# A change to a kernel

A Trainium2 kernel in raw Bass. Each change is traced through the code before it is run; then its result is given, and at the end why.

## The inputs

From the reference program:

~~~python
D_MODEL = 1024
BATCH = 1
SEQ = 1024
DEPTH = 1
MIX_WIDTH = D_MODEL
PLE_DIM = 256
DA_WIDTH = MIX_WIDTH // 2
DA_HEADS = 4
DA_V_DIM = DA_WIDTH // DA_HEADS
DA_HEAD_DIM = DA_V_DIM // 2
ROT_DIM = DA_HEAD_DIM // 4
ROPE_THETA = 500000.0
Q_BLOCK = 128
HG_WIDTH = MIX_WIDTH - DA_WIDTH
HG_HEADS = 4
HG_KEY_DIM = HG_WIDTH // HG_HEADS
HG_VAL_DIM = HG_WIDTH // HG_HEADS
CHUNK = 64
D_FF = 2816
CONV_WIDTH = 3
EPS = 1e-6
IN_SPLIT_SIZES = (
    DA_HEADS * 2 * DA_HEAD_DIM,
    DA_HEADS * 2 * DA_HEAD_DIM,
    DA_HEADS * DA_V_DIM,
    HG_HEADS * HG_KEY_DIM,
    HG_HEADS * HG_KEY_DIM,
    HG_HEADS * HG_KEY_DIM,
    HG_HEADS * HG_VAL_DIM,
    HG_HEADS * HG_VAL_DIM,
)
IN_COLS = sum(IN_SPLIT_SIZES)
IN_SPLIT_POINTS = tuple(int(c) for c in np.cumsum(IN_SPLIT_SIZES)[:-1])
HEAD_DIM = 64
CONV_HEADS = 4
ATTN_HEADS = 8
SGU_HEADS = 4
CONV_W = CONV_HEADS * HEAD_DIM
ATTN_W = ATTN_HEADS * HEAD_DIM
SGU_W = SGU_HEADS * HEAD_DIM
D_MIX = CONV_W + ATTN_W + SGU_W
def setup_inputs(seed=0):
    out = dict(first_inputs(seed))
    for name, value in second_inputs(seed + 1).items():
        if name != "x":
            out[name + "_2"] = value
    return out
def setup_inputs(seed=0):
    import zlib
    import numpy as np
    out = dict(_drawn_inputs(seed))
    spreads = {}
    factors = {'lam_q1': 64.0,
     'hg_lb_gamma': 3.104,
     'ffn_conv_b': 5.149,
     'norm_ple_g': 6.537,
     'q_norm_g_2': 5.144,
     'k_norm_g_2': 7.132,
     'sgu_norm_g_2': 6.376,
     'sgu_b_2': 4.696,
     'norm3_g_2': 36.358}
    for name, (base, spread) in spreads.items():
        noise = np.random.default_rng([zlib.crc32(name.encode()), seed]).standard_normal(out[name].shape)
        drawn = base * np.exp(spread * noise) if base else spread * noise
        out[name] = jnp.asarray(drawn.astype(out[name].dtype))
    for name, factor in factors.items():
        out[name] = (out[name] * factor).astype(out[name].dtype)
    return out
~~~

## The kernel

This version passes the check below. Parts that the changes do not touch are left out, as marked.

~~~python
from contextlib import ExitStack
import numpy as np
import concourse.bass as bass
from concourse import mybir
F32 = mybir.dt.float32
F32R = mybir.dt.float32r
I32 = mybir.dt.int32
ALU = mybir.AluOpType
ACT = mybir.ActivationFunctionType
AX_X = mybir.AxisListType.X
P = 128
T = 1024
HALF = 512
KT = 8
FT = 22
# ... lines 16 to 20 left out
HEADS = 4
LEVELS = 7
# ... lines 23 to 28 left out
for _name, _n in (("norm_mix", 8), ("norm_ffn", 8), ("norm_ple", 8), ("final", 8), ("norm1", 8),
                  ("norm2", 8), ("norm3", 8), ("conv_w0", FT), ("conv_w1", FT), ("conv_w2", FT),
# ... lines 31 to 60 left out
U_SU = U_CV1 + 3
U_OUT2 = U_SU + 2
U_F1 = []
U_F2 = []
_u = U_OUT2 + KT
# ... lines 66 to 84 left out
F_FF = F_MIX + KT
F_MIX2 = F_FF + FT
F_FF2 = F_MIX2 + KT
Q_MIX, Q_FFN, Q_PLE, Q_1, Q_2, Q_3 = range(0, 6 * KT, KT)
# ... lines 89 to 96 left out
def filling(u0, n, slots, nk=KT, first=0, end=None):
    steps = [(u, hf, k) for u in range(u0, u0 + n) for hf in range(2) for k in range(nk)][first:end]
# ... lines 99 to 113 left out
def bass_two_blocks(nc, io):
    ctx = ExitStack()
    with ctx:
        def at(name, cols, off, dt=F32, parts=P):
            shape = [parts, *cols] if isinstance(cols, tuple) else [parts, cols]
            return nc.alloc_sbuf_tensor_at(name, shape, dt, offset=SBUF_BASE + off)
        def sem(name):
            return ctx.enter_context(nc.semaphore(name))
        KB = 1024
        a_hi = at("a_hi", (KT, T), 0, F32R)
        a_lo = at("a_lo", (KT, T), 32 * KB, F32R)
        b_hi = at("b_hi", (KT, T), 64 * KB, F32R)
        b_lo = at("b_lo", (KT, T), 96 * KB, F32R)
        x = at("x", (KT, T), 128 * KB)
        mix = at("mix", (KT, T), 128 * KB)
# ... lines 129 to 132 left out
        TMP = 188 * KB
        pad_a = at("pad_a", (2, 1032), TMP)
        sq = at("sq", (2, 1032), TMP)
        c_buf = at("c_buf", T, TMP + 8256)
        ss = at("ss", T, TMP + 8256 + 4096)
        CST = TMP + 8256 + 8192
# ... lines 139 to 151 left out
        S0 = 64 * KB
# ... lines 153 to 156 left out
        dqs = [[at(f"dqs{m}_even", T, (152 + 4 * m) * KB, F32R) for m in range(2)],
               [at(f"dqs{m}_odd", T, TMP + 8256 + 4096 * m, F32R) for m in range(2)]]
        dkk = [[at(f"dkk{m}_even", T, S0 + (53 + 4 * m) * KB, F32R) for m in range(2)],
               [at(f"dkk{m}_odd", T, TMP + 4096 * m, F32R) for m in range(2)]]
# ... lines 161 to 175 left out
        hq = [at("hq_even", T, S0), at("hq_odd", T, TMP)]
        hz = [[at("hzf_even", T, S0 + 4 * KB), at("hzb_even", T, S0 + 8 * KB)],
              [at("hzf_odd", T, TMP + 4 * KB), at("hzb_odd", T, TMP + 8256 + 4096)]]
# ... lines 179 to 188 left out
        hmask = at("hmask", (LEVELS, P), TMP + 8256, I32)
        def decays(l):
            if l == 0:
                return hf_, 0
            return hdec, 2 * (T - (T >> (l - 1)))
        def strided(tile, first, *dims):
            whole = tile[:, :, :] if len(tile.shape) == 3 else tile[:, :]
            return bass.AP(tensor=whole.tensor, offset=first, ap=[whole.ap[0], *dims])
        def halves(tile, l, first, n):
            hs = 1 << l
            return strided(tile, first, [2 * hs, n // (2 * hs)], [T + hs, 2], [1, hs])
        sk = [at("sk_even", (2, T), S0), at("sk_odd", (2, T), 128 * KB)]
        sv = at("sv", T, S0 + 8 * KB)
        svt = at("svt", (KT, P), S0 + 12 * KB)
        sb = at("sb", (4, HALF), S0 + 16 * KB)
        sa = at("sa", (4, HALF), S0 + 24 * KB)
        srem = at("srem", (2, T + 8), S0 + 32 * KB)
        sw = at("sw", (4, HALF), S0 + 41 * KB)
        swt = at("swt", (4, HALF), S0 + 49 * KB)
        past = at("past", T, TMP)
        ctri = at("ctri", P, TMP + 4 * KB)
# ... lines 210 to 216 stand in the diff
        gmask = at("gmask", P, S0 + 35 * KB)
        p_raw = at("p_raw", (PT, T), S0 + 56 * KB)
        emb = [at(f"emb{k}", T, S0 + (4 * k if k < 6 else 8 + 4 * k) * KB) for k in range(KT)]
        fsq = at("fsq", (2, T), S0 + 40 * KB)
        fss = at("fss", (2, T), S0 + 48 * KB)
        ps = ctx.enter_context(nc.psum_tensor("ps", [P, 8, HALF], F32))
        def banks(a, n=2):
            return ps[:, a:a + n, :].rearrange("p a b -> p (a b)")
        x_back = nc.dram_tensor("x_back", (P, KT, T), F32, kind="Internal").ap()
        rope = nc.dram_tensor("rope", (3, 8, T), F32, kind="Internal").ap()
        param_in = sem("param_in")
        w_in = [sem(f"w_in{s}") for s in range(2)]
        w_hi_done = sem("w_hi_done")
        w_split = sem("w_split")
        acc_full = sem("acc_full")
        acc_free = sem("acc_free")
        x_in = [sem(f"x_in{k}") for k in range(KT)]
        x_out = sem("x_out")
# ... lines 235 to 276 left out
        mix_ready = sem("mix_ready")
# ... lines 278 to 309 left out
        gs_mm = sem("gs_mm")
        conv_done = sem("conv_done")
        act_done = sem("act_done")
        f_hi = sem("f_hi")
        f_lo = sem("f_lo")
# ... lines 315 to 326 left out
        g_done = sem("g_done")
# ... lines 328 to 333 left out
        def _(sp_):
# ... lines 335 to 384 left out
            def weights(name, u0, n, cols=(T, T), first=0):
# ... lines 386 to 391 left out
                with sp_.Fori(first, n // 2, 1) as i:
# ... lines 393 to 395 left out
            weights("w_mix", U_DA, U_OUT, first=(3 * HEADS + 4) // 2)
# ... lines 397 to 411 left out
            weights("w_mix2", U_SB, U_OUT2 - U_SB)
            weights("w_out2", U_OUT2, KT)
# ... lines 414 to 422 left out
        def _(pool):
# ... lines 424 to 430 left out
            def split(u0, n, cols=(T, T)):
                def one_unit(u, s, turn, first):
                    if not first:
                        pool.wait_ge(w_in[s], 16 * (turn + 1))
# ... lines 435 to 438 left out
                    nc.gpsimd.tensor_tensor(w_lo[:, s, 0:cols[s]], w_raw[:, s, 0:cols[s]],
                                            w_hi[:, s, 0:cols[s]].bitcast(F32), ALU.subtract).then_inc(w_split, 1)
# ... lines 441 to 461 left out
        def _(pe):
            mm = nc.tensor.matmul
            def k_step(u, hf, k, s, hi, lo, nk, bank=None, free=None):
                bank = hf if bank is None else bank
                if k == 0 and hf == 0:
                    pe.wait_ge(w_split, u + 1)
                if k == 0 and free is not None:
                    pe.wait_ge(acc_free, free)
                elif k == 0 and bank == hf and not (isinstance(u, int) and half_no(u, hf) <= 2):
                    pe.wait_ge(acc_free, half_no(u, hf) - 2)
                cols = slice(hf * HALF, hf * HALF + HALF)
                wh, wl = w_hi[:, s, k * P:(k + 1) * P], w_lo[:, s, k * P:(k + 1) * P]
                mm(ps[:, bank, :], wh, hi[:, k, cols], start=(k == 0), stop=False)
                mm(ps[:, bank, :], wh, lo[:, k, cols], start=False, stop=False)
                last = mm(ps[:, bank, :], wl, hi[:, k, cols], start=False, stop=(k == nk - 1))
                if k == nk - 1:
                    last.then_inc(acc_full, 1)
                return last
            def gemm_half(u, hf, s, hi, lo, nk, wait_k=None, first=0, end=None):
                for k in range(first, nk if end is None else end):
                    if wait_k:
                        wait_k(k)
                    k_step(u, hf, k, s, hi, lo, nk)
            def fill(slot):
                for u, hf, k in slot:
                    k_step(u, hf, k, u % 2, a_hi, a_lo, KT)
            def fill_out(slot):
                for u, hf, k in slot:
                    if u == U_OUT and hf == 0:
                        pe.wait_ge(f_lo, F_MIX + k + 1)
                    j = u - U_OUT
                    if k == 0 and j == 1:
                        pe.wait_ge(mix_ready, 2 * HEADS - 1)
                    free = half_no(u, hf) - (4 if 0 < j < 7 else 2)
                    k_step(u, hf, k, u % 2, a_hi, a_lo, HEADS, out_bank(j, hf), free)
            def gated_half(u, hf, k):
# ... lines 498 to 505 left out
                last = mm(ps[:, hf, :], wl, mg_hi[k][:, cols], start=False, stop=(k == HEADS - 1))
                if k == HEADS - 1:
                    last.then_inc(acc_full, 1)
            def gemm(u, s, hi, lo, nk, wait_k=None):
                gemm_half(u, 0, s, hi, lo, nk, wait_k)
                gemm_half(u, 1, s, hi, lo, nk)
            def gemm_loop(u0, n, hi, lo, nk, wait_k=None, first=0):
                with pe.Fori(first, n // 2, 1) as i:
                    for s in range(2):
                        gemm(u0 + 2 * i + s, s, hi, lo, nk, wait_k if s == 0 else None)
            def down_loop(u0, n, f):
                for hf in range(2):
                    for k in range(n - 1):
                        if hf == 0:
                            pe.wait_ge(f_lo, f - n + k + 1)
                        k_step(u0, hf, k, 0, b_hi, b_lo, n)
                pe.wait_ge(f_lo, f)
                for hf in range(2):
                    k_step(u0, hf, n - 1, 0, b_hi, b_lo, n)
                for hf in range(2):
                    for k in range(n):
                        k_step(u0 + 1, hf, k, 1, b_hi, b_lo, n, 2 + hf)
                gemm_loop(u0, KT, b_hi, b_lo, n, first=1)
            def st_sums(src, rhs, ncol, first=0, more=False):
                for c in range(KT):
                    last = mm(ps[:, 7, first + c * ncol:first + (c + 1) * ncol], src[:, c * P:(c + 1) * P],
                              rhs, start=True, stop=True)
                if not more:
                    last.then_inc(st_sum, 1)
            def st_bcast(n, ncol, bank, first=0, more=False):
                pe.wait_ge(st_inv, n + 1)
                rows_ = P // ncol
                for c in range(KT):
                    for j in range(ncol):
                        at_ = first + ncol * c + j
                        lhs = sm[:, 3, at_:at_ + 1].to_broadcast([P, rows_])
                        last = mm(ps[rows_ * j:rows_ * (j + 1), bank + c // 4, (c % 4) * P:(c % 4 + 1) * P],
                                  lhs, ident[:, :], start=True, stop=True)
                if not more:
                    last.then_inc(st_bc, 1)
            def transposes(src, bank, done):
                for c in range(KT):
                    last = nc.tensor.transpose(ps[:, bank + c // 4, (c % 4) * P:(c % 4 + 1) * P],
                                               src[:, c * P:(c + 1) * P], ident[:, :])
                last.then_inc(done, 1)
            def normed_unit(n, q0, u0, ss_count):
                gemm_half(u0, 0, 0, a_hi, a_lo, KT, lambda k: pe.wait_ge(h_lo, q0 + k + 1))
                pe.wait_ge(ss_ready, ss_count)
                st_sums(ss, one, 1)
                gemm_half(u0, 1, 0, a_hi, a_lo, KT)
# ... lines 556 to 561 left out
            for k in range(KT):
                pe.wait_ge(h_lo, k + 1)
                for u in range(2):
                    for hf in range(2):
                        k_step(u, hf, k, u, a_hi, a_lo, KT, 2 * u + hf)
            pe.wait_ge(ss_ready, KT)
            st_sums(ss, one, 1)
            for k in range(2):
                k_step(2, 0, k, 0, a_hi, a_lo, KT, 4)
            st_bcast(N_MIX, 1, 5)
            for k in range(2, KT):
                k_step(2, 0, k, 0, a_hi, a_lo, KT, 4)
            def scores(h, qt, m):
# ... lines 575 to 581 left out
                for hf in range(2):
                    last = mm(ps[:, 2 + 2 * m + hf, :], dqz[m][:, t], dkl[h % 2][:, hf * HALF:(hf + 1) * HALF],
                              start=False, stop=True)
                last.then_inc(scored, 1)
            def turn_weights(h, qt, r):
# ... lines 587 to 590 left out
                for c in range(4):
                    last = nc.tensor.transpose(ps[:, 6, c * P:(c + 1) * P],
                                               de0[:, g % 2, (4 * r + c) * P:(4 * r + c + 1) * P],
                                               ident[:, :])
                last.then_inc(w_tr, 1)
            def weigh(h, qt):
# ... lines 597 to 599 left out
                for c in range(KT):
                    if c % 4 == 0:
                        pe.wait_ge(wt_ready, 2 * g + c // 4 + 1)
                    last = mm(ps[:, 7, (qt % 4) * P:(qt % 4 + 1) * P], dvt[:, c, :],
                              dwt[:, c // 4, (c % 4) * P:(c % 4 + 1) * P], start=(c == 0),
                              stop=(c == KT - 1))
                last.then_inc(o_mm, 1)
# ... lines 607 to 610 left out
            gemm_half(U_DA + 2, 1, (U_DA + 2) % 2, a_hi, a_lo, KT)
# ... lines 612 to 614 left out
            for t in (1, 0):
                for hf in range(2):
                    last = mm(ps[:, 2 + 2 * t + hf, :], swapm[:, :], dq[0][:, t, hf * HALF:(hf + 1) * HALF],
                              start=True, stop=True)
                last.then_inc(swapped, 1)
            pe.wait_ge(qk_ready, 1)
            values_turned(0)
            for h in range(HEADS):
# ... lines 623 to 627 left out
                for qt in range(KT):
# ... lines 629 to 644 left out
                    if qt == 1 and h:
                        pe.wait_ge(mix_ready, h)
# ... lines 647 to 657 left out
            for h in range(HEADS):
# ... lines 659 to 661 left out
                gemm_half(u + 3, 0, (u + 3) % 2, a_hi, a_lo, KT)
                pe.wait_ge(o_sq, HEADS + h)
                st_sums(hkd_flat if h else ang, one, 1)
                gemm_half(u + 3, 1, (u + 3) % 2, a_hi, a_lo, KT)
                gemm_half(u + 4, 0, (u + 4) % 2, a_hi, a_lo, KT)
# ... lines 667 to 670 left out
                for c in range(KT):
                    last = mm(ps[:, 4 + c // 4, (c % 4) * P:(c % 4 + 1) * P], hatt[:, c * P:(c + 1) * P],
                              hq[h % 2][:, c * P:(c + 1) * P], start=True, stop=True)
                last.then_inc(lvl_mm, 1)
                gemm_half(u + 4, 1, (u + 4) % 2, a_hi, a_lo, KT)
                pe.wait_ge(q_first, h + 1)
                pe.wait_ge(v_ready, HEADS + h + 1)
                for l in range(LEVELS):
                    for g in range(2):
# ... lines 680 to 684 left out
                        for c in range(4 * g, 4 * g + 4):
                            last = mm(ps[:, (4, 2)[l % 2] + g, (c % 4) * P:(c % 4 + 1) * P],
                                      hkd[:, c, :], halves(hqd, l, c * P, P), start=True,
                                      stop=True)
                        last.then_inc(lvl_mm, 1)
                        add(slots[i])
                pe.wait_ge(decayed, 14 * h + 14)
                for d in range(2):
# ... lines 693 to 702 left out
                    for c in range(KT):
                        last = mm(ps[:, 4 + c // 4, (c % 4) * P:(c % 4 + 1) * P], hkd[:, c, :],
                                  hvt[:, c, :], start=True, stop=True)
                    last.then_inc(kv_mm, 1)
                    add(slots[2 * LEVELS + 2 * d + 1])
                pe.wait_ge(state_ready, 2 * h + 2)
                pe.wait_ge(mix_ready, HEADS + h)
                if h + 1 == HEADS:
                    pe.wait_ge(acc_free, half_no(U_OUT + 5, 1))
                for c in range(KT):
# ... lines 713 to 718 left out
                    for n, (lhs, rhs) in enumerate(parts):
                        last = mm(ps[:, 6 + c // 4, (c % 4) * P:(c % 4 + 1) * P], lhs, rhs,
                                  start=(n == 0), stop=(n == len(parts) - 1))
                last.then_inc(ho_mm, 1)
            tail = out_tail()
            fill_out(tail[0])
            pe.wait_ge(o_sq, 2 * HEADS)
            st_sums(hkd_flat, one, 1)
            fill_out(tail[1])
            st_bcast(N_HG + HEADS - 1, 1, 4)
            fill_out(tail[2])
            pe.wait_ge(f_lo, F_MIX + KT - 1)
            for hf in range(2):
                for k in range(HEADS - 1):
                    gated_half(U_OUTH, hf, k)
            pe.wait_ge(f_lo, F_MIX + KT)
            for hf in range(2):
                gated_half(U_OUTH, hf, HEADS - 1)
            for u in range(U_OUTH + 1, U_OUTH + KT):
# ... lines 738 to 748 stand in the diff
                    normed_unit(N_FFN, Q_FFN, U_GU[0], Q_FFN + KT)
                    gemm(U_GU[0] + 1, 1, a_hi, a_lo, KT)
                    gemm_loop(U_GU[0], 2 * n, a_hi, a_lo, KT, first=1)
                else:
                    gemm_loop(U_GU[gi], 2 * n, a_hi, a_lo, KT)
                f += n
                down_loop(U_DN[gi], n, f)
            def embedding(n, q0, u0, turn):
                per = KT // NE
                for v in range(NE):
                    u = u0 + v
                    pe.wait_ge(w_split, u + 1)
                    for t in range(per):
                        for hf in range(2):
                            e = 2 * (per * v + t) + hf
                            if e >= 3:
                                pe.wait_ge(e_out, 2 * KT * turn + e - 2)
                            elif turn:
                                pe.wait_ge(e_out, 2 * KT)
                            c = slice(hf * HALF, (hf + 1) * HALF)
                            for k in range(PT):
                                if e == 0:
                                    pe.wait_ge(p_lo, 2 * turn + k + 1)
                                w = slice((PT * t + k) * P, (PT * t + k + 1) * P)
                                out = ps[:, 2 + e % 3, :]
                                mm(out, w_hi[:, u % 2, w], b_hi[:, 6 + k, c], start=(k == 0), stop=False)
                                mm(out, w_hi[:, u % 2, w], b_lo[:, 6 + k, c], start=False, stop=False)
                                last = mm(out, w_lo[:, u % 2, w], b_hi[:, 6 + k, c], start=False,
                                          stop=(k == PT - 1))
                            if t < per - 1 or hf == 0:
                                last.then_inc(e_mm, 1)
                    last.then_inc(acc_full, 2)
# ... lines 781 to 785 left out
                gemm_loop(u0 + NE, KT, a_hi, a_lo, KT)
            embedding(N_PLE, Q_PLE, U_PLE, 0)
            gemm_half(U_SB, 0, 0, a_hi, a_lo, KT, lambda k: pe.wait_ge(h_lo, Q_1 + k + 1))
# ... lines 789 to 791 left out
            gemm_half(U_SB, 1, 0, a_hi, a_lo, KT)
            st_bcast(N_1, 1, 5)
            for c in range(KT):
                last = mm(ps[:, 2 + c // 4, (c % 4) * P:(c % 4 + 1) * P], sm[:, 0, c:c + 1].to_broadcast([P, P]),
                          ident[:, :], start=True, stop=True)
            last.then_inc(st_bc, 1)
# ... lines 798 to 806 left out
            def turn(p, n, hh):
# ... lines 808 to 811 left out
                for b in range(w // P):
                    last = nc.tensor.transpose(ps[:, 6, b * P:(b + 1) * P],
                                               sw[:, 2 * (s % 2) + hh, b * P:(b + 1) * P], ident[:, :])
                last.then_inc(sw_tr, 1)
            def values(p, n):
# ... lines 817 to 821 left out
                for b in range(w // P):
                    for hh in range(2):
                        r = slice(64 * hh, 64 * hh + 64)
                        last = mm(ps[r, 7, (j % 4) * P:(j % 4 + 1) * P], svt[:, k0 // P + b, r],
                                  swt[:, 2 * (s % 2) + hh, b * P:(b + 1) * P], start=(masked and b == 0),
                                  stop=((j < 4 or not masked) and b == w // P - 1), skip_group_check=True)
                last.then_inc(so_mm, 2)
            gemm(U_SB + 1, 1, a_hi, a_lo, KT)
            for p in range(HEADS):
                u = U_SB + 3 * p
                gemm_half(u + 2, 0, (u + 2) % 2, a_hi, a_lo, KT)
# ... lines 833 to 841 left out
                gemm_half(u + 2, 1, (u + 2) % 2, a_hi, a_lo, KT, end=3)
                st_bcast(N_QK + p, 2, 4, 0, True)
                st_bcast(N_QK + p, 2, 2, 16)
                gemm_half(u + 2, 1, (u + 2) % 2, a_hi, a_lo, KT, first=3)
# ... lines 846 to 851 left out
                for n in range(NSEG + 2):
# ... lines 853 to 858 left out
                    for hh in range(2):
                        if 1 <= n <= NSEG:
                            turn(p, n - 1, hh)
                        if n <= NSEG:
                            fill(slots[2 * n + hh])
            def proj(u, hf):
                gemm_half(u, hf, u % 2, a_hi, a_lo, KT)
# ... lines 866 to 868 left out
            def gate_mix(j):
                pe.wait_ge(gt_ready, 2)
                if j:
                    pe.wait_ge(g_done, 2)
                for hh in range(2):
                    for c in range(KT):
                        last = mm(ps[:, 4 + 2 * hh + c // 4, (c % 4) * P:(c % 4 + 1) * P], gvt[:, j, c, :],
                                  gw[:, 2 * j + hh, :], start=True, stop=True)
                last.then_inc(gs_mm, 1)
            for j in range(2):
                gemm(U_SV + j, (U_SV + j) % 2, a_hi, a_lo, KT)
            proj(U_CV1, 0)
            pe.wait_ge(so_out, 2 * HEADS)
            pe.wait_ge(g_sq, 2)
            st_sums(c_buf, blk2, 2, 0, True)
            st_sums(ss, blk2, 2, 16)
            proj(U_CV1, 1)
            proj(U_CV1 + 1, 0)
            st_bcast(N_SG, 2, 4, 0, True)
            st_bcast(N_SG, 2, 2, 16)
            proj(U_CV1 + 1, 1)
            gate_transposes(0, 6)
            proj(U_CV1 + 2, 0)
            gate_transposes(1, 2)
            proj(U_CV1 + 2, 1)
            pe.wait_ge(gw_ready, 1)
            gate_mix(0)
# ... lines 896 to 902 stand in the diff
                    normed_unit(N_2, Q_2, U_F1[0], Q_2 + KT)
                    gemm(U_F1[0] + 1, 1, a_hi, a_lo, KT)
                    gemm_loop(U_F1[0], n, a_hi, a_lo, KT, first=1)
                else:
                    gemm_loop(U_F1[gi], n, a_hi, a_lo, KT)
                f += n
                down_loop(U_F2[gi], n, f)
            embedding(N_3, Q_3, U_PLE2, 1)
        @block.vector
        def _(dve):
            tt = nc.vector.tensor_tensor
            ts = nc.vector.tensor_scalar
            stt = nc.vector.scalar_tensor_tensor
            steps = [0]
            def step(ins):
                ins.then_inc(dve_step, 1)
                steps[0] += 1
                dve.wait_ge(dve_step, steps[0])
# ... lines 921 to 924 left out
            def leave(u, dst, first=0, bank=0):
                for hf in range(2):
                    dve.wait_ge(acc_full, half_no(u, hf))
                    tt(dst[:, first + hf * HALF:first + (hf + 1) * HALF], ps[:, bank + hf, :],
                       rstd[:, hf * HALF:(hf + 1) * HALF], ALU.mult).then_inc(acc_free, 1)
            def leave_half(u, hf, dst, bank=None):
                dve.wait_ge(acc_full, half_no(u, hf))
                tt(dst[:, hf * HALF:(hf + 1) * HALF], ps[:, hf if bank is None else bank, :], rstd[:, hf * HALF:(hf + 1) * HALF],
                   ALU.mult).then_inc(acc_free, 1)
            def evict(slot, u0, dsts):
                for u, hf in finished(slot):
                    leave_half(u, hf, dsts[u - u0])
            def prep(q, k, gain, xk):
                dve.wait_ge(h_hi, q + k + 1)
                stt(a_lo[:, k, :], xk, gain, a_hi[:, k, :].bitcast(F32), ALU.mult,
                    ALU.subtract).then_inc(h_lo, 1)
# ... lines 941 to 966 left out
            step(tt(dcol("g0", 0, 8), col("gamma0", 0, 8), dcol("lb", 0, 8), ALU.subtract))
            tt(dcol("g1", 0, 8), col("gamma1", 0, 8), dcol("lb", 0, 8), ALU.subtract).then_inc(g_ready, 1)
            def table(n, off):
# ... lines 970 to 972 left out
                step(ts(w, w, MAGIC, None, ALU.subtract))
# ... lines 974 to 988 left out
            step(stt(dcol("neg_lam"), dcol("lame", 1), LAMBDA_INIT, dcol("lame", 0), ALU.subtract,
                     ALU.subtract))
# ... lines 991 to 996 left out
            for k in range(KT):
                dve.wait_ge(x_in[k], 16)
                dve.wait_ge(h_hi, k + 1)
                stt(a_lo[:, k, :], x[:, k, :], col("norm_mix", k), a_hi[:, k, :].bitcast(F32), ALU.mult,
                    ALU.subtract).then_inc(h_lo, 1)
# ... lines 1002 to 1006 left out
            leave(U_DA, dq[0][:, 1, :])
            leave(U_DA + 1, dq[0][:, 0, :], 0, 2)
            leave_half(U_DA + 2, 0, dv[:, :], 4)
            dve.wait_ge(cs_in, 128)
            leave_half(U_DA + 2, 1, dv[:, :])
# ... lines 1012 to 1044 left out
            def low(h, t, m):
# ... lines 1046 to 1048 left out
                ins = tt(dkl[h % 2][r, :] if t else dqs[h % 2][m][o, :], dq[h % 2][r, t, :], hi, ALU.subtract)
                if m:
                    ins.then_inc(qk_low, 1)
            def da_norm(h, bank):
                dve.wait_ge(st_bc, N_DA + h + 1)
                stt(mix[:, h, :], mix[:, h, :], dcol("subln"), banks(bank), ALU.mult,
                    ALU.mult).then_inc(mix_ready, 1)
# ... lines 1056 to 1101 left out
            def hg_norm(h, bank):
                dve.wait_ge(st_bc, N_HG + h + 1)
                step(stt(mix[:, HEADS + h, :], mix[:, HEADS + h, :], col("hgn"), banks(bank), ALU.mult,
                         ALU.mult))
                dve.wait_ge(silu_done, h + 1)
                tt(mix[:, HEADS + h, :], mix[:, HEADS + h, :], hg[:, :], ALU.mult).then_inc(mix_ready, 1)
            def mix_low(k, lo, hi):
                dve.wait_ge(f_hi, F_MIX + k + 1)
                tt(lo, mix[:, k, :], hi.bitcast(F32), ALU.subtract).then_inc(f_lo, 1)
# ... lines 1111 to 1116 left out
            for h in range(HEADS):
# ... lines 1118 to 1128 left out
                def decay_pairs(l):
                    src, first = decays(l)
                    dst, to = decays(l + 1)
                    n = T >> (l + 1)
                    step(tt(strided(dst, to, [n, 2], [1, n]), strided(src, first, [2 * n, 2], [2, n]),
                            strided(src, first + 1, [2 * n, 2], [2, n]), ALU.mult))
# ... lines 1135 to 1143 left out
                leave_half(u + 3, 0, hv[:, :])
# ... lines 1145 to 1150 left out
                leave_half(u + 3, 1, hv[:, :])
                if h == 0:
                    da_norm(HEADS - 1, 6)
                else:
                    hg_norm(h - 1, 6)
                    dve.wait_ge(mix_ready, HEADS + h)
                leave_half(u + 4, 0, hg[:, :])
# ... lines 1158 to 1161 left out
                leave_half(u + 4, 1, hg[:, :])
                dve.wait_ge(q_first, h + 1)
                def decay(l, g):
                    hs, n = 1 << l, HALF >> (l + 1)
                    src, first = decays(l)
                    nb = T >> l
                    at_ = first + g * (nb // 2)
# ... lines 1169 to 1197 left out
                for d in range(2):
                    n = 2 * h + d
                    dve.wait_ge(kv_mm, n + 1)
                    far, first = decays(LEVELS)
                    order = range(KT) if d == 0 else range(KT - 1, -1, -1)
                    order = list(order)
                    for a, c in zip(order[:-1], order[1:]):
                        kv = ps[:, 4 + a // 4, (a % 4) * P:(a % 4 + 1) * P]
                        dst = hk[:, d, c * P:(c + 1) * P]
                        if a == order[0]:
                            ins = nc.vector.tensor_copy(dst, kv)
                        else:
                            ins = stt(dst, hk[:, d, a * P:(a + 1) * P],
                                      far[:, first + KT * d + a:first + KT * d + a + 1], kv, ALU.mult, ALU.add)
                        if c == order[-1]:
                            ins.then_inc(state_ready, 1)
                        else:
                            step(ins)
                    if d == 0:
                        leaves(slots[2 * LEVELS + 1] + slots[2 * LEVELS + 2])
                leaves(slots[2 * LEVELS + 3])
            tail = out_tail()
            add_part(tail[0])
            st_inverse(N_HG + HEADS - 1, 8, 1.0 / P)
            add_part(tail[1])
# ... lines 1223 to 1242 stand in the diff
                    add_to_x(u0 + k, k)
                    dve.wait_ge(acc_free, half_no(u0 + k, 1))
                    prep(q, k, col(gain, k), x[:, k, :])
            def down(u0, last, q=0, gain=None, turn=0):
                if not last:
                    add_to_x(u0, 0)
                    add_to_x(u0 + 1, 1, bank=2)
                    with dve.Fori(2, KT, 1) as i:
                        for hf in range(2):
                            dve.wait_ge(acc_full, half_no(u0 + i, hf))
                            xk = x[:, bass.ds(i, 1), hf * HALF:(hf + 1) * HALF].rearrange("p a b -> p (a b)")
                            tt(xk, ps[:, hf, :], xk, ALU.add).then_inc(acc_free, 1)
                    return
                add_to_x(u0, 0)
                step(nc.vector.memset(ss[:, :], 0.0))
                for k in range(KT):
                    if k:
                        add_to_x(u0 + k, k, bank=2 if k == 1 else 0)
                    dve.wait_ge(acc_free, half_no(u0 + k, 1))
                    prep(q, k, col(gain, k), x[:, k, :])
                    if 1 <= k <= PT:
                        split_embedding(turn, k - 1)
# ... lines 1265 to 1276 left out
            def hidden_tile(u, s, f, fi):
                if not (isinstance(fi, int) and fi < 2):
                    dve.wait_ge(f_lo, f - 1)
                leave(u, pad_a[:, s, :], 1)
# ... lines 1281 to 1290 left out
                leave(u + 1, pad_a[:, s, :], 1)
# ... lines 1292 to 1294 left out
            def remainder(f, s, j, first):
                dve.wait_ge(f_hi, f + 1)
                lo = b_lo[:, bass.ds(j, 1), :].rearrange("p a b -> p (a b)")
                hi = b_hi[:, bass.ds(j, 1), :].rearrange("p a b -> p (a b)").bitcast(F32)
                tt(lo, pad_a[:, s, first:first + T], hi, ALU.subtract).then_inc(f_lo, 1)
            def split_embedding(turn, k):
                dve.wait_ge(p_hi, 2 * turn + k + 1)
                tt(b_lo[:, 6 + k, :], p_raw[:, k, :], b_hi[:, 6 + k, :].bitcast(F32),
                   ALU.subtract).then_inc(p_lo, 1)
# ... lines 1304 to 1317 left out
            def final_low(k):
                dve.wait_ge(h_hi, Q_1 + k + 1)
                stt(a_lo[:, k, :], x[:, k, :], dcol("fin_n1", k), a_hi[:, k, :].bitcast(F32), ALU.mult,
                    ALU.subtract).then_inc(h_lo, 1)
# ... lines 1322 to 1325 left out
            def embedding(u0, turn, rs):
                if turn == 0:
                    step(nc.vector.memset(fss[:, :, :], 0.0))
                dve.wait_ge(rstd_ready, rs)
                dve.wait_ge(ss_ready, Q_PLE + KT if turn == 0 else Q_3 + KT)
                dve.wait_ge(e_out, 2 * KT * (turn + 1))
                for k in range(KT):
                    leave(u0 + NE + k, pad_a[:, 0, :])
                    for hf in range(2):
                        c = slice(hf * HALF, (hf + 1) * HALF)
                        dve.wait_ge(pg_sig, 2 * (KT * turn + k) + hf + 1)
# ... lines 1337 to 1343 left out
                    dve.wait_ge(x_done, KT * turn + k + 1)
                    if turn == 0:
# ... lines 1346 to 1365 left out
            leave(U_SB, sk[0][:, 0, :])
# ... lines 1367 to 1370 left out
            def remains(p, n, hh):
# ... lines 1372 to 1377 left out
                first = 1.0 if masked else srem[:, hh, top:top + 1]
                also = past[:, T - w:T] if masked else past[:, 0:w]
                nc.vector.tensor_tensor_scan(srem[:, hh, top - w:top][:, ::-1],
                                             sb[:, 2 * (s % 2) + hh, 0:w][:, ::-1], also[:, ::-1], first,
# ... lines 1382 to 1397 left out
            leave(U_SB + 1, sk[0][:, 1, :])
            for p in range(HEADS):
                u = U_SB + 3 * p
                n = N_QK + p
                leave_half(u + 2, 0, sv[:, :])
                st_inverse(n, 32, 1.0 / 64)
                dve.wait_ge(st_bc, n + 1)
                for t, gain in enumerate((dcol("qn"), col("kn"))):
                    stt(sk[p % 2][:, t, :], sk[p % 2][:, t, :], gain, banks(4 - 2 * t), ALU.mult,
                        ALU.mult).then_inc(qk2_ready, 1)
                leave_half(u + 2, 1, sv[:, :])
# ... lines 1409 to 1422 left out
            def short_conv(j):
# ... lines 1424 to 1428 left out
                tt(mix[:, j, :], cc[:, 0, :], cc[:, 2, :], ALU.mult).then_inc(mix_ready, 1)
                dve.wait_ge(mix_ready, 2 * HEADS + j + 1)
            def gate_bias(j):
                dve.wait_ge(gs_mm, j + 1)
                for hh in range(2):
                    r = slice(64 * hh, 64 * hh + 64)
                    tt(chunks(mix[r, 6 + j, :], P), banks(4 + 2 * hh)[r, :].rearrange("p (n t) -> p n t", t=P),
                       gb[r, j, :].rearrange("p (o t) -> p o t", o=1).to_broadcast([64, KT, P]),
                       ALU.add).then_inc(g_done, 1)
            def gate(j):
                dve.wait_ge(g_done, 2 * j + 2)
                dve.wait_ge(gelu_done, j + 3)
                tt(mix[:, 6 + j, :], mix[:, 6 + j, :], gu[:, j, :], ALU.mult).then_inc(mix_ready, 1)
            dve.wait_ge(so_out, 2 * HEADS)
            step(nc.vector.memset(cp[:, 0:2], 0.0))
            leave(U_SV, gv[:, 0, :])
            short_conv(0)
            leave(U_SV + 1, gv[:, 1, :])
            leave(U_CV1, cc[:, 0, :])
            st_inverse(N_SG, 32, 1.0 / 64)
            leave_half(U_CV1 + 1, 0, cc[:, 1, :])
            dve.wait_ge(gate_in, 48)
            tt(gw[:, :, :], gw[:, :, :], gmask[:, :].rearrange("p (o t) -> p o t", o=1)
               .to_broadcast([P, 4, P]), ALU.mult).then_inc(gw_ready, 1)
            dve.wait_ge(st_bc, N_SG + 1)
            for j in range(2):
                stt(gv[:, j, :], gv[:, j, :], col("sgu_g", j), banks(4 - 2 * j), ALU.mult,
                    ALU.mult).then_inc(gn_ready, 1)
            leave_half(U_CV1 + 1, 1, cc[:, 1, :])
            leave(U_CV1 + 2, cc[:, 2, :])
            gate_bias(0)
            short_conv(1)
# ... lines 1461 to 1469 stand in the diff
            def hidden2(u, s, f, fi):
                if not (isinstance(fi, int) and fi < 2):
                    dve.wait_ge(f_lo, f - 1)
                if not (isinstance(fi, int) and fi < 1):
                    dve.wait_ge(fx_ready, FT + fi)
                leave(u, c_buf[:, :])
                dve.wait_ge(acc_free, half_no(u, 1))
                stt(pad_a[:, s, 0:T], c_buf[:, :], 0.0, c_buf[:, :], ALU.max, ALU.mult).then_inc(fx_ready, 1)
                dve.wait_ge(fx_ready, FT + fi + 1)
            fi = 0
            for gi, n in enumerate(GROUPS2):
                def pair2(i):
                    for s in range(2):
                        t = fi + 2 * i + s
                        hidden2(U_F1[gi] + 2 * i + s, s, F_FF2 + t, t)
                        remainder(F_FF2 + t, s, 2 * i + s, 0)
                if gi == 0:
                    pair2(0)
# ... lines 1488 to 1494 left out
        def _(act):
            def av(out, in_, f, **kw):
                return nc.scalar.activation(out, in_, f, **kw)
# ... lines 1498 to 1509 left out
            def prep(q, k, gain, xk):
                av(a_hi[:, k, :], xk, ACT.Copy, scale=gain).then_inc(h_hi, 1)
# ... lines 1512 to 1517 left out
            def keep_rstd(bc):
                act.wait_ge(st_bc, bc)
                av(rstd[:, :], banks(5), ACT.Copy).then_inc(rstd_ready, 1)
# ... lines 1521 to 1526 left out
            for k in range(KT):
                act.wait_ge(x_in[k], 16)
                prep(Q_MIX, k, col("norm_mix", k), x[:, k, :])
                if k < 2:
                    act.wait_ge(w_in[k], 16)
                    av(w_hi[:, k, :], w_raw[:, k, :], ACT.Copy).then_inc(w_hi_done, 1)
# ... lines 1533 to 1551 left out
            def turned(h, qt, r):
# ... lines 1553 to 1556 left out
                av(dwt[:, r, :], ps[:, 6, :], ACT.Copy).then_inc(wt_ready, 1)
                if r == 1 and qt in (3, 7):
                    act.wait_ge(o_mm, g + 1)
                    hf = qt // 4
                    av(mix[:, h, hf * HALF:(hf + 1) * HALF], ps[:, 7, :], ACT.Copy).then_inc(o_out, 1)
            def high_q(h, m):
                act.wait_ge(qk_ready, 2 * h + 2)
                r = slice(64 * m, 64 * m + 64)
                ins = av(dqs[h % 2][m][r, :], dq[h % 2][r, 0, :], ACT.Copy)
                if m:
                    ins.then_inc(qk_high, 1)
            def high_k(h, m):
                act.wait_ge(qk_ready, 2 * h + 1)
                r, o = slice(64 * m, 64 * m + 64), slice(64 * (1 - m), 64 * (1 - m) + 64)
                av(dkk[h % 2][m][o, :], dq[h % 2][r, 1, :], ACT.Copy)
                ins = av(dkk[h % 2][m][r, :], dq[h % 2][r, 1, :], ACT.Copy)
                if m:
                    ins.then_inc(qk_high, 1)
            def value_rows(h):
# ... lines 1576 to 1578 left out
                av(dvt[:, :, :], banks(4).rearrange("p (c e) -> p c e", c=KT), ACT.Copy).then_inc(v_ready, 1)
# ... lines 1580 to 1583 left out
            for h in range(HEADS):
# ... lines 1585 to 1604 left out
                av(ang[:, :], mix[:, h, :], ACT.Square).then_inc(o_sq, 1)
            act.dma_start(hmask[:, :, :], io["hmask"]).then_inc(hmask_in, 16)
            def mix_high(k, hi):
                act.wait_ge(mix_ready, k + 1)
                act.wait_ge(acc_full, half_no(U_OUT - 1, 1))
                av(hi, mix[:, k, :], ACT.Copy).then_inc(f_hi, 1)
            for h in range(HEADS):
# ... lines 1612 to 1619 left out
                av(hvt[:, :, :], banks(2).rearrange("p (c e) -> p c e", c=KT), ACT.Copy).then_inc(v_ready, 1)
                for l in range(LEVELS):
                    for g in range(2):
# ... lines 1623 to 1626 left out
                        hs = 1 << l
                        av(hkd_flat[:, g * HALF:(g + 1) * HALF].rearrange("p (n h t) -> p n h t", h=2, t=hs),
                           halves(hk, l, g * HALF, HALF), ACT.Copy).then_inc(k_joined, 1)
                        i = 2 * l + g
                        if h + 1 == HEADS and i < HEADS:
                            mix_high(i, a_hi[:, i, :])
                        elif h + 1 == HEADS and 6 <= i <= 8:
                            mix_high(i - 2, mg_hi[i - 6][:, :])
                for d in range(2):
                    act.wait_ge(kd_tr, 2 * h + d + 1)
                    if d:
                        act.wait_ge(kv_mm, 2 * h + 1)
                    av(hkd[:, :, :], banks(2).rearrange("p (c e) -> p c e", c=KT),
                       ACT.Copy).then_inc(kdt_ready, 1)
                act.wait_ge(acc_free, half_no(u + 4, 1))
                av(hg[:, :], hg[:, :], ACT.Silu).then_inc(silu_done, 1)
                act.wait_ge(ho_mm, h + 1)
                av(mix[:, HEADS + h, :], banks(6), ACT.Copy).then_inc(ho_out, 1)
# ... lines 1645 to 1656 stand in the diff
                    act.wait_ge(acc_free, half_no(u0 + k, 1))
                    prep(q, k, col(gain, k), x[:, k, :])
            def high(f, s, j, first, fx):
                until(fx_ready, fx)
                av(b_hi[:, bass.ds(j, 1), :].rearrange("p a b -> p (a b)"), pad_a[:, s, first:first + T],
                   ACT.Copy).then_inc(f_hi, 1)
            def round_embedding(turn):
                act.wait_ge(p_in, 16 * (turn + 1))
                for k in range(PT):
                    av(b_hi[:, 6 + k, :], p_raw[:, k, :], ACT.Copy).then_inc(p_hi, 1)
            mix_high(KT - 1, mg_hi[3][:, :])
            preps(Q_FFN, U_OUTH, "norm_ffn")
            st_sqrt(N_FFN, 8)
            keep_rstd(N_FFN + 1)
            fi = 0
            for gi, n in enumerate(GROUPS1):
                with act.Fori(0, n // 2, 1) as i:
                    for s in range(2):
# ... lines 1675 to 1681 left out
            def final_high(k):
                av(a_hi[:, k, :], x[:, k, :], ACT.Copy, scale=dcol("fin_n1", k)).then_inc(h_hi, 1)
            def embedding(u0, turn, n):
                for e in range(2 * KT):
# ... lines 1686 to 1691 left out
                    else:
                        act.wait_ge(e_mm, (KT - 1) * (2 * turn + e // KT) + e % KT + 1)
                    ins = av(emb[k][:, c], ps[:, 2 + e % 3, :], ACT.Copy)
                    ins.then_inc(e_out, 1)
                    if e % KT == KT - 1:
                        act.wait_ge(e_out, 2 * KT * turn + e + 1)
                        act.sem_inc(acc_free, 2)
                keep_rstd(n + 1)
                for k in range(KT):
# ... lines 1701 to 1704 left out
                    if turn == 0 and k == KT - 1:
                        for j in range(3):
                            final_high(j)
                    act.wait_ge(x_done, KT * turn + k + 1)
                    if turn:
# ... lines 1710 to 1721 left out
            for k in range(KT):
                act.wait_ge(xf_ready, k + 1)
                act.dma_start(x_back[:, k, :], x[:, k, :]).then_inc(x_out, 16)
            def betas(p, n, hh, rest):
# ... lines 1726 to 1729 left out
                if rest:
# ... lines 1731 to 1738 left out
            def turned_weights(p, n, hh):
# ... lines 1740 to 1744 left out
                av(swt[:, 2 * (s % 2) + hh, 0:w], ps[:, 6, 0:w], ACT.Copy).then_inc(swt_ready, 1)
            def out_rows(p, n):
                j, _, _, masked = SEGS[n]
                if j % 4 == 3 and (j < 4 or not masked):
                    act.wait_ge(so_mm, 2 * (NSEG * p + n) + 2)
                    c = slice(j // 4 * HALF, (j // 4 + 1) * HALF)
                    av(mix[:, 2 + p, c], ps[:, 7, :], ACT.Copy).then_inc(so_out, 1)
# ... lines 1752 to 1757 left out
            for p in range(HEADS):
                st_sqrt(N_QK + p, 32)
                act.wait_ge(x_out, 16 * KT)
                for n in range(NSEG + 2):
# ... lines 1762 to 1764 left out
                    if n == 0:
                        act.wait_ge(sv_tr, p + 1)
                        av(svt[:, :, :], banks(6).rearrange("p (c e) -> p c e", c=KT),
                           ACT.Copy).then_inc(sv_ready, 1)
# ... lines 1769 to 1777 left out
                    if n == 10 and p + 1 < HEADS:
                        square(p + 1, 0)
                if p + 1 < HEADS:
                    square(p + 1, 1)
            act.wait_ge(so_out, 2 * HEADS)
            act.dma_start(gw[:, :, :], io["gw"]).then_inc(gate_in, 16)
            act.dma_start(gb[:, :, :], io["gb"]).then_inc(gate_in, 16)
            act.dma_start(gmask[:, :], io["gmask"]).then_inc(gate_in, 16)
            for j in range(2):
                act.wait_ge(acc_free, half_no(U_SV + j, 1))
                av(gv[:, j, :], gv[:, j, :], ACT.Gelu).then_inc(gelu_done, 1)
                act.wait_ge(gelu_done, j + 1)
                act.wait_ge(st_sum, N_SG)
                av((c_buf, ss)[j][:, :], gv[:, j, :], ACT.Square).then_inc(g_sq, 1)
            st_sqrt(N_SG, 32)
            for j in range(2):
                act.wait_ge(g_tr, j + 1)
                av(gvt[:, j, :, :], banks(6 - 4 * j).rearrange("p (c e) -> p c e", c=KT),
                   ACT.Copy).then_inc(gt_ready, 1)
# ... lines 1797 to 1803 stand in the diff
            fi = 0
            for gi, n in enumerate(GROUPS2):
                with act.Fori(0, n // 2, 1) as i:
                    for s in range(2):
                        t = fi + 2 * i + s
                        high(F_FF2 + t, s, 2 * i + s, 0, FT + t + 1)
                fi += n
            round_embedding(1)
            preps(Q_3, U_F2[-1], "norm3")
            embedding(U_PLE2, 1, N_3)
def constants():
    f = np.float32
    ident = np.eye(P, dtype=f)
    cst = np.zeros((P, 8), f)
    cst[:, 0] = 1.0
    cst[:64, 1] = 1.0
    cst[64:, 2] = 1.0
    half = 8
# ... lines 1822 to 1838 left out
def kernel(**inputs):
# ... lines 1840 to 1855 left out
    vecs = {
        "norm_mix": cols(v["norm_mix_g"], 8), "norm_ffn": cols(v["norm_ffn_g"], 8),
        "norm_ple": cols(v["norm_ple_g"], 8), "final": cols(v["final_norm_g"], 8),
        "norm1": cols(v["norm1_g_2"], 8), "norm2": cols(v["norm2_g_2"], 8),
# ... lines 1860 to 1910 left out
~~~

## The check

Each version is built for the chip and then run in the instruction-level simulator with its race detector on. The run must end, and the outputs must be finite and agree with the reference within bounds. A version can fail by a data race, a semaphore race, a deadlock, NaN or inf, wrong values, a read of memory that it has not written, or a refusal by the build. The simulator fills memory that was never written with NaN and refuses most reads of bytes that still belong to an earlier tile.

## Change 1, to the kernel above

~~~diff
--- before.py
+++ after.py
@@ -210,7 +210,7 @@
         cc = at("cc", (3, T), S0)
         cp = at("cp", T + 8, S0 + 12 * KB)
         gv = at("gv", (2, T), S0 + 20 * KB)
-        gu = at("gu", (2, T), S0 + 40 * KB)
+        gu = at("gu", (2, T), TMP)
         gvt = at("gvt", (2, KT, P), S0 + 48 * KB)
         gw = at("gw", (4, P), S0 + 32 * KB)
         gb = at("gb", (2, P), S0 + 34 * KB)
@@ -738,11 +738,6 @@
                 for hf in range(2):
                     for k in range(HEADS):
                         gated_half(u, hf, k)
-            def mixed_out(u0, f0):
-                gemm_half(u0, 0, 0, b_hi, b_lo, KT, lambda k: pe.wait_ge(f_lo, f0 + k + 1))
-                gemm_half(u0, 1, 0, b_hi, b_lo, KT)
-                gemm(u0 + 1, 1, b_hi, b_lo, KT)
-                gemm_loop(u0, KT, b_hi, b_lo, KT, first=1)
             f = F_FF
             for gi, n in enumerate(GROUPS1):
                 if gi == 0:
@@ -896,7 +891,16 @@
             gemm(U_SU, U_SU % 2, a_hi, a_lo, KT)
             gate_mix(1)
             gemm(U_SU + 1, (U_SU + 1) % 2, a_hi, a_lo, KT)
-            mixed_out(U_OUT2, F_MIX2)
+            for hf in range(2):
+                for k in range(KT - 1):
+                    if hf == 0:
+                        pe.wait_ge(f_lo, F_MIX2 + k + 1)
+                    k_step(U_OUT2, hf, k, 0, b_hi, b_lo, KT)
+            pe.wait_ge(f_lo, F_MIX2 + KT)
+            for hf in range(2):
+                k_step(U_OUT2, hf, KT - 1, 0, b_hi, b_lo, KT)
+            gemm(U_OUT2 + 1, 1, b_hi, b_lo, KT)
+            gemm_loop(U_OUT2, KT, b_hi, b_lo, KT, first=1)
             f = F_FF2
             for gi, n in enumerate(GROUPS2):
                 if gi == 0:
@@ -1223,20 +1227,16 @@
             hg_norm(HEADS - 1, 4)
             add_part(tail[2])
             mix_low(KT - 1, mg_lo[3][:, :], mg_hi[3][:, :])
-            def split_mix(f0, m0):
-                dve.wait_ge(mix_ready, m0 + KT)
-                for k in range(KT):
-                    dve.wait_ge(f_hi, f0 + k + 1)
-                    tt(b_lo[:, k, :], mix[:, k, :], b_hi[:, k, :].bitcast(F32),
-                       ALU.subtract).then_inc(f_lo, 1)
+            def rest(k):
+                dve.wait_ge(f_hi, F_MIX2 + k + 1)
+                tt(b_lo[:, k, :], mix[:, k, :], b_hi[:, k, :].bitcast(F32), ALU.subtract).then_inc(f_lo, 1)
             def add_to_x(u, k, old=None, bank=0):
                 for hf in range(2):
                     c = slice(hf * HALF, (hf + 1) * HALF)
                     dve.wait_ge(acc_full, half_no(u, hf))
                     tt(x[:, k, c], ps[:, bank + hf, :], x[:, k, c] if old is None else old[:, c],
                        ALU.add).then_inc(acc_free, 1)
-            def out_projection(u0, f0, m0, turn, q, gain):
-                split_mix(f0, m0)
+            def out_projection(u0, turn, q, gain):
                 step(nc.vector.memset(ss[:, :], 0.0))
                 for k in range(KT):
                     dve.wait_ge(x_in[k], 16 * turn)
@@ -1461,9 +1461,16 @@
             leave(U_SU, gu[:, 0, :])
             gate_bias(1)
             gate(0)
-            leave(U_SU + 1, gu[:, 1, :])
+            dve.wait_ge(g_done, 4)
+            rest(0)
+            rest(1)
+            leave_half(U_SU + 1, 0, gu[:, 1, :])
+            for k in range(2, KT - 1):
+                rest(k)
+            leave_half(U_SU + 1, 1, gu[:, 1, :])
             gate(1)
-            out_projection(U_OUT2, F_MIX2, 2 * HEADS - 4, 3, Q_2, "norm2")
+            rest(KT - 1)
+            out_projection(U_OUT2, 3, Q_2, "norm2")
             st_inverse(N_2, 8, 1.0 / T)
             dve.wait_ge(ss_ready, Q_2 + KT)
             dve.wait_ge(rstd_ready, 5)
@@ -1645,12 +1652,13 @@
                 act.wait_ge(ho_out, h + 1)
                 av(hkd_flat, mix[:, HEADS + h, :], ACT.Square).then_inc(o_sq, 1)
             st_sqrt(N_HG + HEADS - 1, 8)
-            def split_mix(f0, m0, source):
-                act.wait_ge(mix_ready, m0 + KT)
+            def rounded(first, last, m):
+                act.wait_ge(mix_ready, m)
+                for k in range(first, last):
+                    av(b_hi[:, k, :], mix[:, k, :], ACT.Copy).then_inc(f_hi, 1)
+            def load_x(source):
                 for k in range(KT):
-                    av(b_hi[:, k, :], mix[:, k, :], ACT.Copy).then_inc(f_hi, 1)
-                for k in range(KT):
-                    act.wait_ge(f_lo, f0 + k + 1)
+                    act.wait_ge(f_lo, F_MIX2 + k + 1)
                     act.dma_start(x[:, k, :], source[:, k, :]).then_inc(x_in[k], 16)
             def preps(q, u0, gain):
                 for k in range(KT):
@@ -1797,7 +1805,12 @@
             for j in range(2):
                 act.wait_ge(acc_free, half_no(U_SU + j, 1))
                 av(gu[:, j, :], gu[:, j, :], ACT.Gelu).then_inc(gelu_done, 1)
-            split_mix(F_MIX2, 2 * HEADS - 4, x_back)
+                if j == 0:
+                    rounded(0, 6, 2 * HEADS + 2)
+                    rounded(6, 7, 2 * HEADS + 3)
+                else:
+                    rounded(7, 8, 2 * HEADS + 4)
+            load_x(x_back)
             preps(Q_2, U_OUT2, "norm2")
             st_sqrt(N_2, 8)
             keep_rstd(N_2 + 1)
~~~

### Trace

1. Hunks in diff order.
- `gu` moves from `S0 + 40 * KB` (104 to 112 KB) to `TMP` (188 to 196 KB).
- PE: `mixed_out` is removed.
- PE: unit `U_OUT2` is unrolled, with k 0..6 of both halves, then k = 7 of both. It touches banks 0 and 1, slot 0 and `f_lo`. `gemm` and `gemm_loop` follow as before.
- DVE: `split_mix` becomes `rest(k)`, and `out_projection` loses its split and two parameters.
- DVE: after `gate(0)` come a wait on `g_done` 4, `rest(0)` and `rest(1)`, half 0 of `U_SU + 1`, `rest(2..6)`, half 1, `gate(1)` and `rest(7)`.
- ACT: `split_mix` becomes `rounded` and `load_x`.
- ACT: `rounded` runs inside the Gelu loop, with `mix_ready` thresholds 10, 11 and 12.

2. Space for `gu`. It takes 2 * 1024 * 4 = 8192 bytes at TMP. `c_buf` starts at TMP + 8256, so `c_buf` and `ss` are clear of it. The aliases are `pad_a`, `sq`, `past`, `ctri` and the odd-head buffers of the first block. Why move it? The old place is b_lo[2..3], which `rest(2)` and `rest(3)` now write before `gate(1)` reads gu[1]. The move is needed and removes that overlap.

3. Is anything at TMP still live at `leave(U_SU, gu[:, 0, :])`? `past` and `ctri` belong to the attention segments. DVE has passed `dve.wait_ge(so_out, 2 * HEADS)`, and the final attention output depends on the last weights. The squares of this phase go to `(c_buf, ss)[j]`, not to `sq`. The body of `short_conv` is partly left out, but it runs on DVE before this leave and ends with `dve.wait_ge(mix_ready, 2 * HEADS + j + 1)`. No printed line leaves a reader at TMP.

4. Later writers at TMP. `pad_a` is written by `hidden2`, and `sq` by norm code that is left out. gu[0] is last read by `gate(0)`, which gives `mix_ready` 11. gu[1] is last read by `gate(1)`, which gives 12. ACT waits for 12 before `rounded(7, 8, ...)`, then gives the eighth `f_hi`, which DVE's `rest(7)` awaits. Everything in `out_projection` and after is behind `rest(7)` on DVE, and `load_x` is behind `f_lo`. Squares of the new x need x loaded and added, so they come after. Closed.

5. The `mix_ready` thresholds. The first block ends at 8. `short_conv(0)` gives 9, `short_conv(1)` 10, `gate(0)` 11 and `gate(1)` 12. The old wait was 2 * 4 - 4 + 8 = 12, which agrees. All increments here come from DVE in one order, so 10 cannot be met by a gate. `gate_bias` increments `g_done`, not `mix_ready`.

6. `rounded(0, 6, 10)` reads mix[0..5]. mix[0..1] are complete at 10. mix[2..5] were written by ACT's `out_rows`, and ACT passed `so_out` 8. It writes b_hi[0..5], which is S0 + 0 to 24 KB.
- `cc` is 0 to 12 KB and `cp` begins at 12 KB. Their last printed use is `short_conv(1)`, done at 10.
- gv[0] is 20 to 24 KB. Its last readers are the PE transposes behind `g_tr`, and ACT waited `act.wait_ge(g_tr, j + 1)` for both j.
`rounded(6, 7, 11)` writes 24 to 28 KB, gv[1], behind `g_tr` 2, and reads mix[6] after `gate(0)`. `rounded(7, 8, 12)` writes 28 to 32 KB, with no gate buffer there. Closed.

7. b_lo writes, S0 + 32 to 64 KB. b_lo[0] covers `gw` (32 to 34), `gb` (34 to 35) and `gmask` (35 to 35.5). `gw` is read by `gate_mix(1)`, whose `gs_mm` 2 is awaited in `gate_bias(1)`. `gb` is read by `gate_bias(1)` itself, two instructions giving `g_done` 3 and 4. Could `rest(0)` overtake those reads? The added `dve.wait_ge(g_done, 4)` closes it. `gmask` was read before `gw_ready`, which precedes `gate_mix`. b_lo[4..5], 48 to 56 KB, is exactly `gvt`, read last by `gate_mix(1)` and covered by the same `gs_mm` 2. `swt` (49 to 57 KB) is finished once `so_out` is 8. b_lo[6..7] aliases `p_raw`, whose second load has its waits left out. The first embedding is over, and the load for the second had to avoid these same buffers before; its unseen wait cannot be checked.

8. Deadlock walk.
- DVE: `leave(U_SU)`, then `gate_bias(1)` needs `gs_mm` 2, which PE gives between `U_SU` and `U_SU + 1`.
- `gate(0)` needs `gelu_done` 3. ACT gives it after `acc_free` for `U_SU`, before any `rounded`.
- `rest(0)` and `rest(1)` need `f_hi` F_MIX2 + 1 and + 2, from `rounded(0, 6)`, which needs only 10.
- Half 0 of `U_SU + 1` needs only `acc_full`. PE's bank waits for it are met by `leave(U_SU)`.
- `rest(6)` needs the seventh `f_hi`. ACT gives it in the j = 0 branch after `mix_ready` 11, and `gate(0)` is already issued.
- Half 1 leaves, so ACT's j = 1 wait on `acc_free` is met. `gelu_done` 4 frees `gate(1)`, then 12, `f_hi` 8 and `rest(7)`.
No cycle.

9. PE `U_OUT2`. First trip: `f_lo` F_MIX2 + 1, then `k_step(..., 0, 0, ...)` waits `w_split` and `acc_free` at half_no - 2, which is half 0 of `U_SU + 1`. DVE releases it after `rest(1)`. Trip k = 6 needs F_MIX2 + 7, given by `rest(6)` before half 1 leaves. For hf = 1, k = 0 the wait is for half 1 of `U_SU + 1`, left next without needing PE's new work. Then F_MIX2 + 8 and k = 7 for both halves, with `acc_full` incremented half 0 first, as `half_no` expects. Each bank gets `start` only at k = 0. The Trainium skill gives the cleared zero region as one bank by the quadrants written, so open groups in banks 0 and 1 do not disturb each other. The weight slot stays in use until the second `acc_full`, as before.

10. Does PE see b_hi[k] complete? `f_lo` k + 1 comes from `rest(k)`, which waited `f_hi` k + 1. DVE and ACT are strict FIFO per the Trainium skill's queue notes, and each semaphore sits on its producing instruction. The counts are cumulative and every threshold is reached in k order.

11. x reload. `x` and `mix` share 128 to 160 KB. `load_x` waits `f_lo` F_MIX2 + k + 1 before writing x[k], so both readers of mix[k] have finished; `gate(1)` and mix[7] precede through 12. `x_in` still reaches its third 16, matching turn 3. The `acc_free` counts of the two `leave_half` calls equal those of `leave`. Other callers of the changed helpers would lie in left-out lines; ACT's first block calls `preps` directly and its lows use `mix_low`, so none is implied.

12. Forecast. The riskiest access is b_lo[0] written over `gb` and `gw`, closed by `dve.wait_ge(g_done, 4)`. Next is `gu` at TMP, closed by the `so_out` wait and the chain through `mix_ready` 12. Counts, order and values are preserved. The remaining risk is in left-out users of TMP and of `p_raw`. A pass is expected.

Verdict before the run: it passes the check (chance of passing: 88 in 100).

### Result

The version passed the check. It also gave the right result on a Trainium2 chip.

## Why change 1 passed

A near version failed with a data race:

~~~text
RaceCondition: Single-core race (core 0)
WRITE(b_lo_52) without proper synchronization with prior op READ(gb_148) which is DVE instruction #1430, but this WRITE is only synchronized with DVE instructions through #1429.
Prior Instruction I-15407 : DVE TensorTensor wait:S[gs_mm]>=2 out=[dt.float32@mix_54_set+7168:[[8192, 64], [1, 1024]]] in=[dt.float32@ps_set+2048:[[4096, 64], [1, 1024]], dt.float32@gb_148_set+128:[[256, 64], [0, 8], [1, 128]]] op=AluOpType.add  update:S[g_done]++1
[cut]
~~~

From that version to this one:

~~~diff
--- before.py
+++ after.py
@@ -1462,4 +1462,5 @@
             gate_bias(1)
             gate(0)
+            dve.wait_ge(g_done, 4)
             rest(0)
             rest(1)
~~~

The place most easily broken is `rest(0)`. It writes `b_lo[:, 0, :]` at S0 + 32 to 36 KB, which covers `gw`, `gb` and `gmask`, soon after `gate_bias(1)` reads `gb`. The added `dve.wait_ge(g_done, 4)` keeps it right: the two adds of `gate_bias(1)` give the third and fourth increments.

Without that line, the near version ran into a race. The message names the read of `gb` by an add that waits for `gs_mm` 2, reads PSUM from element 2048 (bank 4) and writes `mix` from element 7168 (`mix[7]`). That is `gate_bias(1)` with `hh` 0. The write was ordered only through instruction #1429, while the read is #1430. `gate(0)` waits only for `g_done` 2 and `gelu_done` 3, and `f_hi` for `rest(0)` depends on `mix_ready` 10, given before `gate_bias(1)`, so none of these covers it.

In the kernel before the change, `split_mix` waited for `mix_ready` 12. That comes after `gate(1)`, which waits for `g_done` 4.

The deciding rule comes from the message: the checker wants synchronization, here a semaphore wait, between a read and a later overlapping write, even on one engine, as here on DVE. `gw` and `gvt` are covered by `gs_mm` 2. The moved `gu` is protected by `so_out` 8 before it and by `mix_ready` 12 after it.

The trace in hindsight. The forecast was right. Step 7 decided it: it found `gb` under b_lo[0], asked whether `rest(0)` could overtake the reads, and closed it with the `g_done` wait; the near version's message confirms that pair. The counts recompute: `mix_ready` 9 to 12, `g_done` 3 and 4, `gu` 8192 bytes, `gvt` at 48 to 56 KB. Steps 3, 4, 7 and 11 rested partly on left-out lines: the body of `short_conv`, the writers of `sq`, the second load of `p_raw`, and other callers of the removed helpers. The pass settles these for the checker, and the chip gave the right result. No second fault was named.

To carry over. When a split of per-tile work is moved earlier on the same engine, list every small buffer under each destination tile, and check that a semaphore wait covers the last reader of each, counting all the increments that reader's loop gives.
